# A change to a kernel

A Trainium2 kernel in Tile for eight cores. Each change is traced through the code before it is run; then its result is given, and at the end why.

## The inputs

From the reference program:

~~~python
D_MODEL = 2048
BATCH = 1
SEQ = 256
DEPTH = 1
CHUNK = 64
EPS = 1e-6
NEG_INF = -1e30
GMLP_BLOCK = 128
GMLP_GROUPS = 8
GMLP_WIDTH = 1024
GMLP_GROUP_DIM = GMLP_WIDTH // GMLP_GROUPS
ATT_HEADS = 16
ATT_HEAD_DIM = 64
ATT_WIDTH = ATT_HEADS * ATT_HEAD_DIM
LEFT_CHUNKS = 8
BAND = LEFT_CHUNKS + 1
MAX_REL = 256
N_BRANCH = 2
IN_COLS = 2 * GMLP_WIDTH + 3 * ATT_WIDTH + N_BRANCH * D_MODEL
N_GROUPS = 4
EXPERTS_PER_GROUP = 8
TOP_K = 2
D_EXPERT = 512
N_MOD = 6
kernel_name = 'hybrid_gmlp_bandattn_hmoe_adaln'
_drawn_inputs = setup_float32
def setup_float32(seed: int = 0) -> dict:
    key = jax.random.key(0)
    ks = jax.random.split(key, 24)
    f32 = jnp.float32
    L, D = DEPTH, D_MODEL
    def nrm(k, shape, scale):
        return jax.random.normal(k, shape, f32) * scale
    return {
        'x': nrm(ks[0], (BATCH, SEQ, D), 1.0),
        'c': nrm(ks[1], (BATCH, D), 1.0),
        'ada_w': nrm(ks[2], (L, D, N_MOD * D), 0.5 * D ** -0.5),
        'ada_b': nrm(ks[3], (L, N_MOD * D), 0.02),
        'norm1_g': 1.0 + nrm(ks[4], (L, D), 0.1),
        'w_in': nrm(ks[5], (L, D, IN_COLS), D ** -0.5),
        'gmlp_ln_g': 1.0 + nrm(ks[6], (L, GMLP_WIDTH), 0.1),
        'gmlp_ln_b': nrm(ks[7], (L, GMLP_WIDTH), 0.02),
        'gmlp_w_s': nrm(ks[8], (L, GMLP_GROUPS, GMLP_BLOCK, GMLP_BLOCK), GMLP_BLOCK ** -0.5),
        'gmlp_b_s': 1.0 + nrm(ks[9], (L, GMLP_GROUPS, GMLP_BLOCK), 0.1),
        'rel_bias': nrm(ks[10], (L, ATT_HEADS, 2 * MAX_REL + 1), 0.5),
        'w_branch_a': nrm(ks[11], (L, GMLP_WIDTH, D), GMLP_WIDTH ** -0.5),
        'w_branch_b': nrm(ks[12], (L, ATT_WIDTH, D), ATT_WIDTH ** -0.5),
        'w_out': nrm(ks[13], (L, D, D), D ** -0.5),
        'norm2_g': 1.0 + nrm(ks[14], (L, D), 0.1),
        'w_group': nrm(ks[15], (L, D, N_GROUPS), D ** -0.5),
        'w_expert': nrm(ks[16], (L, N_GROUPS, D, EXPERTS_PER_GROUP), D ** -0.5),
        'w1': nrm(ks[17], (L, N_GROUPS, EXPERTS_PER_GROUP, D, D_EXPERT), D ** -0.5),
        'w3': nrm(ks[18], (L, N_GROUPS, EXPERTS_PER_GROUP, D, D_EXPERT), D ** -0.5),
        'w2': nrm(ks[19], (L, N_GROUPS, EXPERTS_PER_GROUP, D_EXPERT, D), D_EXPERT ** -0.5),
        'final_g': 1.0 + nrm(ks[20], (D,), 0.1),
    }
def setup_float32(seed=0):
    import zlib
    import numpy as np
    out = dict(_drawn_inputs(seed))
    spreads = {}
    factors = {'ada_b': 2.756,
     'gmlp_ln_g': 4.019,
     'gmlp_ln_b': 30.306,
     'gmlp_b_s': 4.245,
     'rel_bias': 3.328}
    for name, (base, spread) in spreads.items():
        noise = np.random.default_rng([zlib.crc32(name.encode()), seed]).standard_normal(out[name].shape)
        drawn = base * np.exp(spread * noise) if base else spread * noise
        out[name] = jnp.asarray(drawn.astype(out[name].dtype))
    for name, factor in factors.items():
        out[name] = (out[name] * factor).astype(out[name].dtype)
    return out
def setup_inputs():
    return {k: jnp.asarray(v).astype(jnp.bfloat16) for k, v in setup_float32(0).items()}
~~~

## The kernel

This version passes the check below.

~~~python
import contextlib
import concourse.bass as bass
from concourse import mybir
from concourse.masks import make_identity
G = [list(range(8))]
F32 = mybir.dt.float32
BF = mybir.dt.bfloat16
ALU = mybir.AluOpType
AF = mybir.ActivationFunctionType
AX = mybir.AxisListType
EPS = 1e-6
DEPTH = 3
BUFS = 25
CAP = 128
NEG = -1e30
def input_shard_spec():
    ax = ("core_a", "core_b", "hbm")
    return {
        "c": (None, ax),
        "ada_w": (None, ax, None),
        "norm2_g": (None, ax),
        "gmlp_ln_g": (None, ax),
        "gmlp_ln_b": (None, ax),
        "gmlp_w_s": (None, ax, None, None),
        "gmlp_b_s": (None, ax, None),
        "rel_bias": (None, ax, None),
        "w_branch_a": (None, None, ax),
        "w_branch_b": (None, None, ax),
        "w_out": (None, None, ax),
        "w_group": (None, ax, None),
        "w_expert": (None, None, ax, None),
        "w1": (None, None, ax, None, None),
        "w3": (None, None, ax, None, None),
        "w2": (None, None, ax, None, None),
        "final_g": (ax,),
    }
class Stream:
    def __init__(self, tc, pool, bufs):
        self.tc, self.nc, self.pool, self.bufs = tc, tc.nc, pool, bufs
        self.srcs, self.tiles, self.used, self.gone, self.dmas = [], [], 0, set(), []
    def load(self, dst, src):
        d = self.nc.sync.dma_start(out=dst, in_=src)
        if len(self.dmas) >= DEPTH:
            self.tc.add_manual_dep(d.ins, self.dmas[-DEPTH].ins.name, mybir.DependencyInfo(mybir.DependencyClass.Sync, mybir.DependencyReason.DATA), reason="queue depth")
        self.dmas.append(d)
    def add(self, shape, src, cut=1):
        self.srcs.append((shape, src, cut))
        return len(self.srcs) - 1
    def pump(self):
        while len(self.tiles) < len(self.srcs) and len(self.tiles) < self.used + self.bufs:
            shape, src, cut = self.srcs[len(self.tiles)]
            t = self.pool.tile(shape, BF, name=f"w{len(self.tiles)}", tag="w")
            n = shape[1] // cut
            for i in range(cut):
                sl = slice(i * n, (i + 1) * n)
                self.load(t[:, sl], src[:, sl])
            self.tiles.append(t)
    def get(self, i):
        assert i < len(self.tiles), (i, len(self.tiles))
        return self.tiles[i]
    def done(self, i):
        self.gone.add(i)
        while self.used in self.gone:
            self.used += 1
        self.pump()
def kernel(tc, ins, outs):
    nc = tc.nc
    out = outs[0]
    pid = nc.sync.partition_id()
    pv = nc.vector.partition_id()
    V, A, P_, GP = nc.vector, nc.scalar, nc.tensor, nc.gpsimd
    ET = mybir.EngineType
    with contextlib.ExitStack() as st:
        wpool = st.enter_context(tc.tile_pool(name="w", bufs=BUFS))
        sb = st.enter_context(tc.tile_pool(name="sb", bufs=1))
        ps = st.enter_context(tc.tile_pool(name="ps", bufs=8, space=bass.MemoryType.PSUM))
        st.enter_context(tc.manual_schedule(engines={ET.SP, ET.PE, ET.DVE, ET.Activation}))
        def T(shape, dt=F32, name=None, bufs=1, tag=None):
            return sb.tile(shape, dt, name=name, tag=tag or name, bufs=bufs)
        def PS(shape, dt=F32, name="p"):
            return ps.tile(shape, dt, name=name, tag="ps")
        def xchg(dst, src, name, rearrange=None):
            with tc.collective(replica_groups=G, shared_outs=[dst], sems=1, stream=name) as cc:
                (recv,) = cc.sems
                kw = {"rearrange": "R p S f -> S p R f"} if rearrange else {"repeat": "R p f -> S p R f"}
                cc.remote_dma_broadcast_einops(dst, src, remote_sem=recv, **kw)
                cc.wait_inc(recv, 16, acquire=[dst])
        ws = Stream(tc, wpool, BUFS)
        x, ada, win = ins["x"], ins["ada_w"], ins["w_in"]
        xt = T([128, 2, 2048], BF, "xt", tag="b8", bufs=3)
        for tt in range(2):
            ws.load(xt[:, tt, :], x[0, tt * 128:(tt + 1) * 128, :])
        def adat(i):
            return ws.add([128, 2, 1024], ada[0, :, i * 1024:(i + 1) * 1024].rearrange("(k p) f -> p k f", p=128))
        def wcol(base):
            return ws.add([128, 16, 128], win[0, :, bass.ds(pid * 128 + base, 128)].rearrange("(k p) f -> p k f", p=128), 2)
        adaA = [adat(i) for i in range(4)]
        wv, wq, wk, wvb, wu = [wcol(b) for b in (1024, 2048, 3072, 4096, 0)]
        wgt = [ws.add([128, 8, 256], win[0, h * 1024:(h + 1) * 1024, bass.ds(pid * 256 + b, 256)].rearrange("(k p) f -> p k f", p=128))
               for b in (5120, 7168) for h in range(2)]
        wa = ws.add([128, 8, 256], ins["w_branch_a"][0].rearrange("(k p) f -> p k f", p=128))
        wb = ws.add([128, 8, 256], ins["w_branch_b"][0].rearrange("(k p) f -> p k f", p=128))
        wo = [ws.add([128, 8, 256], ins["w_out"][0, h * 1024:(h + 1) * 1024, :].rearrange("(k p) f -> p k f", p=128)) for h in range(2)]
        adaB = [adat(i) for i in range(4, 10)]
        adaC = [adat(i) for i in range(10, 12)]
        ew = []
        for g in range(4):
            w1t = [ws.add([128, 4, 512], ins["w1"][0, g, 0, h * 512:(h + 1) * 512, :].rearrange("(k p) f -> p k f", p=128)) for h in range(4)]
            w3t = [ws.add([128, 4, 512], ins["w3"][0, g, 0, h * 512:(h + 1) * 512, :].rearrange("(k p) f -> p k f", p=128)) for h in range(4)]
            w2t = [ws.add([128, 2048], ins["w2"][0, g, 0, h * 128:(h + 1) * 128, :]) for h in range(4)]
            ew.append((w1t, w3t, w2t))
        ws.pump()
        rows = T([116, 128], BF, "rows")
        crow = T([2, 128], BF, "crow")
        A.dma_start(out=crow[:], in_=ins["c"][0].rearrange("(n f) -> n f", f=128))
        A.dma_start(out=rows[0:96, :], in_=ins["ada_b"][0].rearrange("(n f) -> n f", f=128))
        A.dma_start(out=rows[96:112, :], in_=ins["norm1_g"][0].rearrange("(n f) -> n f", f=128))
        A.dma_start(out=rows[112:114, :], in_=ins["norm2_g"][0].rearrange("(n f) -> n f", f=128))
        idf = T([128, 128], F32, "idf")
        make_identity(nc, idf[:])
        mhalf = T([128, 2], F32, "mhalf")
        GP.memset(mhalf[:], -0.5)
        one1 = T([128, 1], F32, "one1")
        V.memset(one1[:], 1.0)
        wsrc = T([128, 512], BF, "wsrc")
        V.memset(wsrc[:], 0.0)
        onesb = T([128, 128], BF, "onesb")
        V.memset(onesb[:], 1.0)
        onesf = T([128, 128], F32, "onesf")
        V.memset(onesf[:], 1.0)
        idb = T([128, 128], BF, "idb")
        V.tensor_copy(idb[:], idf[:])
        dum = T([128, 1], F32, "dum")
        A.activation(dum[:], one1[:], AF.Gelu)
        def rsqrt(dst, src):
            GP.tensor_tensor(out=dst, in0=src, in1=mhalf[:], op=ALU.pow)
        def warm(n):
            p = PS([128, 512], F32, "warm")
            for _ in range(n):
                P_.matmul(p[:], lhsT=wsrc[:, 0:128], rhs=wsrc[:], start=True, stop=True)
        pcT = PS([128, 2], BF, "pcT")
        P_.transpose(pcT[:], crow[:], idb[0:2, 0:2])
        th = T([128, 2], F32, "th")
        A.activation(th[:], pcT[:], AF.Tanh, scale=0.5)
        ch = T([128, 2], F32, "ch")
        V.tensor_scalar(ch[:], pcT[:], 0.5, None, op0=ALU.mult)
        cs = T([128, 2], BF, "cs")
        V.scalar_tensor_tensor(cs[:], in0=th[:], scalar=1.0, in1=ch[:], op0=ALU.add, op1=ALU.mult)
        rp = PS([128, 116], BF, "rp")
        P_.transpose(rp[:], rows[:], idb[0:116, 0:116])
        vecs = T([128, 116], F32, "vecs")
        V.tensor_copy(vecs[:, 0:114], rp[:, 0:114])
        ab8 = T([128, 96], F32, "ab8")
        V.tensor_scalar(ab8[:], vecs[:, 0:96], 0.125, None, op0=ALU.mult)
        ss = T([128, 2], F32, "ss")
        scr = T([128, 2048], BF, "scr", tag="b4", bufs=5)
        scr1 = T([128, 2048], BF, "scr1", tag="b4", bufs=5)
        scr2 = T([128, 256], BF, "scr2")
        A.activation(scr[:], xt[:, 0, :], AF.Square, accum_out=ss[:, 0:1])
        V.scalar_tensor_tensor(scr1[:], in0=xt[:, 1, :], scalar=1.0, in1=xt[:, 1, :], op0=ALU.mult, op1=ALU.mult, accum_out=ss[:, 1:2])
        rin = T([128, 2], F32, "rin")
        V.tensor_scalar(rin[:], ss[:], 1.0 / 2048, EPS, op0=ALU.mult, op1=ALU.add)
        rstd1 = T([128, 2], F32, "rstd1")
        rsqrt(rstd1[:], rin[:])
        xn = T([128, 2, 2048], BF, "xn", tag="b8", bufs=3)
        for tt in range(2):
            V.tensor_scalar(xn[:, tt, :], xt[:, tt, :], rstd1[:, tt:tt + 1], None, op0=ALU.mult)
        xo = T([128, 2, 256], BF, "xo")
        V.tensor_copy(xo[:], xt[:, :, bass.ds(pv * 256, 256)])
        psA = PS([128, 32], F32, "psA")
        def mvA(i):
            w = ws.get(adaA[i])
            for j in range(8):
                m = i * 8 + j
                for k in range(2):
                    P_.matmul(psA[:, m:m + 1], lhsT=w[:, k, j * 128:(j + 1) * 128], rhs=cs[:, k:k + 1], start=k == 0, stop=k == 1)
            ws.done(adaA[i])
        hT0 = T([128, 16, 256], BF, "hT0", tag="b8", bufs=3)
        def xposes(q):
            tp = PS([128, 4, 256], BF, "tp")
            for j in range(4):
                for tt in range(2):
                    k = q * 4 + j
                    P_.transpose(tp[:, j, tt * 128:(tt + 1) * 128], xn[:, tt, k * 128:(k + 1) * 128], idb[:])
            if q % 2:
                A.copy(hT0[:, q * 4:q * 4 + 4, :], tp[:])
            else:
                V.tensor_copy(hT0[:, q * 4:q * 4 + 4, :], tp[:])
        mvA(0)
        mvA(1)
        mvA(2)
        xposes(0)
        xposes(1)
        mvA(3)
        mAs = T([128, 32], F32, "mAs")
        V.tensor_tensor(out=mAs[:], in0=psA[:], in1=ab8[:, 0:32], op=ALU.add)
        xposes(2)
        xposes(3)
        mAr = T([128, 8, 32], F32, "mAr")
        xchg(mAr[:], mAs[:], "modA")
        wsp = T([128, 128], BF, "wsp")
        GP.dma_start(out=wsp[:], in_=ins["gmlp_w_s"][0, 0])
        lng = T([128, 128], BF, "lng")
        GP.dma_start(out=lng[:], in_=ins["gmlp_ln_g"][0].partition_broadcast(128))
        lnb = T([128, 128], BF, "lnb")
        GP.dma_start(out=lnb[:], in_=ins["gmlp_ln_b"][0].partition_broadcast(128))
        H = T([128, 2, 2, 128], BF, "H")
        rb = ins["rel_bias"][0, 0:2, :]
        GP.dma_start(out=H[:], in_=bass.AP(rb.tensor, rb.offset + 129, [[1, 128], [513, 2], [128, 2], [1, 128]]))
        bsb = T([128, 128], BF, "bsb")
        GP.dma_start(out=bsb[:], in_=ins["gmlp_b_s"][0, 0].partition_broadcast(128))
        J = T([128, 128], BF, "J")
        GP.memset(J[:], 0.0)
        GP.affine_select(out=J[:], in_=J[:], compare_op=ALU.not_equal, fill=1.0, base=-127, pattern=[[1, 128]], channel_multiplier=1)
        U = T([128, 128], BF, "U")
        GP.memset(U[:], 1.0)
        GP.affine_select(out=U[:], in_=U[:], compare_op=ALU.is_gt, fill=0.0, base=0, pattern=[[1, 128]], channel_multiplier=-1)
        iot = T([128, 128], BF, "iot")
        GP.iota(iot[:], pattern=[[1, 128]], base=1, channel_multiplier=0, allow_small_or_imprecise_dtypes=True)
        warm(8)
        mA = T([128, 32], F32, "mA")
        V.tensor_reduce(out=mA[:], in_=mAr[:].rearrange("p r f -> p f r"), axis=AX.X, op=ALU.add)
        A1 = T([128, 16], F32, "A1")
        V.scalar_tensor_tensor(A1[:], in0=mA[:, 16:32], scalar=1.0, in1=vecs[:, 96:112], op0=ALU.add, op1=ALU.mult)
        hT = T([128, 16, 256], BF, "hT", tag="b8", bufs=3)
        for k in range(16):
            if k % 4 == 3:
                A.activation(hT[:, k, :], hT0[:, k, :], AF.Identity, bias=mA[:, k:k + 1], scale=A1[:, k:k + 1])
            else:
                V.tensor_scalar(hT[:, k, :], hT0[:, k, :], A1[:, k:k + 1], mA[:, k:k + 1], op0=ALU.mult, op1=ALU.add)
        def tokmajor(wi):
            w = ws.get(wi)
            p = PS([128, 2, 128], F32, "ptm")
            for tt in range(2):
                for k in range(16):
                    P_.matmul(p[:, tt, :], lhsT=hT[:, k, tt * 128:(tt + 1) * 128], rhs=w[:, k, :], start=k == 0, stop=k == 15)
            ws.done(wi)
            return p
        def chmajor(wi):
            w = ws.get(wi)
            p = PS([128, 256], F32, "pcm")
            for k in range(16):
                P_.matmul(p[:], lhsT=w[:, k, :], rhs=hT[:, k, :], start=k == 0, stop=k == 15)
            ws.done(wi)
            return p
        pv_ = tokmajor(wv)
        vg = T([128, 2, 128], F32, "vg")
        lst = T([128, 2, 2], F32, "lst")
        for tt in range(2):
            A.activation(vg[:, tt, :], pv_[:, tt, :], AF.Gelu, accum_out=lst[:, tt, 0:1])
            V.scalar_tensor_tensor(scr2[:, 0:128], in0=vg[:, tt, :], scalar=1.0, in1=vg[:, tt, :], op0=ALU.mult, op1=ALU.mult, accum_out=lst[:, tt, 1:2])
        A.activation(dum[:], one1[:], AF.Exp)
        lsr = T([128, 8, 4], F32, "lsr")
        xchg(lsr[:], lst[:].rearrange("p a b -> p (a b)"), "ln")
        V.memset(H[0:64, :, 0, 0:64], NEG)
        pq = chmajor(wq)
        qT = T([128, 256], BF, "qT")
        V.tensor_scalar(qT[:], pq[:], 0.125, None, op0=ALU.mult)
        pk = chmajor(wk)
        kT = T([128, 256], BF, "kT")
        V.tensor_copy(kT[:], pk[:])
        SC = []
        for h in range(2):
            hs = slice(h * 64, h * 64 + 64)
            sc = PS([128, 384], F32, "sc")
            for i, (q, kk, off) in enumerate(((0, 0, 0), (1, 0, 1), (1, 1, 0))):
                reg = sc[:, i * 128:(i + 1) * 128]
                P_.matmul(reg, lhsT=qT[hs, q * 128:(q + 1) * 128], rhs=kT[hs, kk * 128:(kk + 1) * 128], start=True, stop=False)
                P_.matmul(reg, lhsT=H[:, h, off, :], rhs=J[:], start=False, stop=True)
            SC.append(sc)
        nmx = T([128, 2, 2], F32, "nmx")
        sme = T([128, 2, 2], F32, "sme")
        pex = T([128, 2, 384], BF, "pex")
        prb = T([128, 2, 384], BF, "prb")
        QS = ((0, slice(0, 128)), (1, slice(128, 384)))
        for h in range(2):
            for qt, sl in QS:
                V.tensor_reduce(out=nmx[:, h, qt:qt + 1], in_=SC[h][:, sl], axis=AX.X, op=ALU.max, negate=True)
                A.activation(pex[:, h, sl], SC[h][:, sl], AF.Exp, bias=nmx[:, h, qt:qt + 1], accum_out=sme[:, h, qt:qt + 1])
        pvb = tokmajor(wvb)
        vb = T([128, 2, 128], BF, "vb")
        A.copy(vb[:], pvb[:])
        for h in range(2):
            V.reciprocal(sme[:, h, :], sme[:, h, :])
            for qt, sl in QS:
                V.tensor_scalar(prb[:, h, sl], pex[:, h, sl], sme[:, h, qt:qt + 1], None, op0=ALU.mult)
        ls = T([128, 2, 2], F32, "ls")
        V.tensor_reduce(out=ls[:].rearrange("p a b -> p (a b)"), in_=lsr[:].rearrange("p r f -> p f r"), axis=AX.X, op=ALU.add)
        V.tensor_scalar(ls[:], ls[:], 1.0 / 1024, None, op0=ALU.mult)
        mu2 = T([128, 2], F32, "mu2")
        V.tensor_tensor(out=mu2[:], in0=ls[:, :, 0], in1=ls[:, :, 0], op=ALU.mult)
        var = T([128, 2], F32, "var")
        V.scalar_tensor_tensor(var[:], in0=ls[:, :, 1], scalar=EPS, in1=mu2[:], op0=ALU.add, op1=ALU.subtract)
        V.tensor_scalar(var[:], var[:], EPS, None, op0=ALU.max)
        rstdl = T([128, 2], F32, "rstdl")
        rsqrt(rstdl[:], var[:])
        pT = T([128, 2, 3, 128], BF, "pT")
        for h in range(2):
            tpp = PS([128, 3, 128], BF, "tpp")
            for i in range(3):
                P_.transpose(tpp[:, i, :], prb[:, h, i * 128:(i + 1) * 128], idb[:])
            if h:
                A.copy(pT[:, h], tpp[:])
            else:
                V.tensor_copy(pT[:, h], tpp[:])
        vn = T([128, 2, 128], BF, "vn")
        vt = T([128, 2, 128], F32, "vt")
        for tt in range(2):
            V.tensor_scalar(vt[:, tt, :], vg[:, tt, :], ls[:, tt, 0:1], rstdl[:, tt:tt + 1], op0=ALU.subtract, op1=ALU.mult)
        GP.tensor_tensor(out=vt[:], in0=vt[:], in1=lng[:].unsqueeze(1).to_broadcast([128, 2, 128]), op=ALU.mult)
        GP.tensor_tensor(out=vn[:], in0=vt[:], in1=lnb[:].unsqueeze(1).to_broadcast([128, 2, 128]), op=ALU.add)
        pu = chmajor(wu)
        ug = T([128, 256], F32, "ug")
        A.activation(ug[:], pu[:], AF.Gelu)
        yb = T([128, 256], BF, "yb")
        py = PS([128, 256], F32, "py")
        for h in range(2):
            hs = slice(h * 64, h * 64 + 64)
            P_.matmul(py[hs, 0:128], lhsT=vb[:, 0, hs], rhs=pT[:, h, 0, :], start=True, stop=True)
            P_.matmul(py[hs, 128:256], lhsT=vb[:, 0, hs], rhs=pT[:, h, 1, :], start=True, stop=False)
            P_.matmul(py[hs, 128:256], lhsT=vb[:, 1, hs], rhs=pT[:, h, 2, :], start=False, stop=True)
        V.tensor_copy(yb[:], py[:])
        ybr = T([128, 8, 256], BF, "ybr", tag="b4", bufs=5)
        xchg(ybr[:], yb[:], "yb")
        wtp = PS([128, 128], BF, "wtp")
        P_.transpose(wtp[:], wsp[:], idb[:])
        WT = T([128, 128], BF, "WT")
        V.tensor_copy(WT[:], wtp[:])
        V.memset(WT[64:128, 0:64], 0.0)
        pm = PS([128, 2, 128], F32, "pm")
        for nb in range(2):
            P_.matmul(pm[:, nb, :], lhsT=vn[:, nb, :], rhs=WT[:], start=True, stop=True)
        ya = T([128, 256], BF, "ya")
        yt = T([128, 2, 128], F32, "yt")
        V.tensor_tensor(out=yt[:], in0=pm[:], in1=bsb[:].unsqueeze(1).to_broadcast([128, 2, 128]), op=ALU.add)
        V.tensor_tensor(out=ya[:], in0=yt[:].rearrange("p a b -> p (a b)"), in1=ug[:], op=ALU.mult)
        yar = T([128, 8, 256], BF, "yar", tag="b4", bufs=5)
        xchg(yar[:], ya[:], "ya")
        Wr = T([128, 2, 36], BF, "Wr")
        GP.dma_start(out=Wr[:, :, 0:4], in_=ins["w_group"][0].rearrange("(k p) f -> p k f", p=128))
        for g in range(4):
            GP.dma_start(out=Wr[:, :, 4 + 8 * g:12 + 8 * g], in_=ins["w_expert"][0, g].rearrange("(k p) f -> p k f", p=128))
        fgb = T([128, 256], BF, "fgb")
        GP.dma_start(out=fgb[:], in_=ins["final_g"][:].partition_broadcast(128))
        tg = T([128, 4, 256], F32, "tg", tag="b4", bufs=5)
        for gi in range(2):
            wA, wB = ws.get(wgt[gi * 2]), ws.get(wgt[gi * 2 + 1])
            pg = PS([128, 2, 256], F32, "pg")
            for dt in range(2):
                for k in range(16):
                    P_.matmul(pg[:, dt, :], lhsT=(wA, wB)[k // 8][:, k % 8, dt * 128:(dt + 1) * 128], rhs=hT[:, k, :], start=k == 0, stop=k == 15)
            A.activation(tg[:, gi * 2:gi * 2 + 2, :], pg[:], AF.Tanh, scale=0.5)
            ws.done(wgt[gi * 2])
            ws.done(wgt[gi * 2 + 1])
        def branch(w, yr, dt):
            p = PS([128, 256], F32, "pb")
            for k in range(8):
                P_.matmul(p[:], lhsT=w[:, k, dt * 128:(dt + 1) * 128], rhs=yr[:, k, :], start=k == 0, stop=k == 7)
            return p
        t1 = T([128, 2, 256], F32, "t1")
        t2 = T([128, 2, 256], F32, "t2")
        pre = T([128, 512], BF, "pre")
        for dt in range(2):
            p = branch(ws.get(wb), ybr, dt)
            V.scalar_tensor_tensor(t1[:, dt, :], in0=tg[:, 2 + dt, :], scalar=1.0, in1=p[:], op0=ALU.add, op1=ALU.mult)
        ws.done(wb)
        for dt in range(2):
            p = branch(ws.get(wa), yar, dt)
            V.scalar_tensor_tensor(t2[:, dt, :], in0=tg[:, dt, :], scalar=1.0, in1=p[:], op0=ALU.add, op1=ALU.mult)
            V.tensor_tensor(out=pre[:, dt * 256:(dt + 1) * 256], in0=t1[:, dt, :], in1=t2[:, dt, :], op=ALU.add)
        ws.done(wa)
        prer = T([128, 8, 512], BF, "prer", tag="b8", bufs=3)
        xchg(prer[:], pre[:], "pre")
        xoT = T([128, 2, 256], F32, "xoT")
        pxo = PS([128, 2, 256], BF, "pxo")
        for dt in range(2):
            for tt in range(2):
                P_.transpose(pxo[:, dt, tt * 128:(tt + 1) * 128], xo[:, tt, dt * 128:(dt + 1) * 128], idb[:])
        V.tensor_copy(xoT[:], pxo[:])
        def modB(tiles, m0, np_, name):
            pb_ = PS([128, 8, np_ * 2], F32, "ps" + name)
            for i, ti in enumerate(tiles):
                w = ws.get(ti)
                for j in range(8):
                    m = i * 8 + j
                    part, s, dt = m // 16, (m % 16) // 2, m % 2
                    for k in range(2):
                        P_.matmul(pb_[:, s, part * 2 + dt:part * 2 + dt + 1], lhsT=w[:, k, j * 128:(j + 1) * 128], rhs=cs[:, k:k + 1], start=k == 0, stop=k == 1)
                ws.done(ti)
            snd = T([128, 8, np_ * 2], F32, name + "s")
            V.tensor_tensor(out=snd[:].rearrange("p s (a t) -> p s a t", t=2), in0=pb_[:].rearrange("p s (a t) -> p s a t", t=2),
                            in1=ab8[:, m0:m0 + 16 * np_].rearrange("p (a s t) -> p s a t", s=8, t=2), op=ALU.add)
            rcv = T([128, 8, np_ * 2], F32, name + "r")
            xchg(rcv[:], snd[:], name, True)
            return rcv
        def modB2(rcv, np_, name):
            m = T([128, np_ * 2], F32, name)
            V.tensor_reduce(out=m[:], in_=rcv[:].rearrange("p r f -> p f r"), axis=AX.X, op=ALU.add)
            return m
        def wout(dt):
            p = PS([128, 256], F32, "po")
            for k in range(16):
                P_.matmul(p[:], lhsT=ws.get(wo[k // 8])[:, k % 8, dt * 128:(dt + 1) * 128],
                          rhs=prer[:, k // 2, (k % 2) * 256:(k % 2) * 256 + 256], start=k == 0, stop=k == 15)
            return p
        rB = modB(adaB, 32, 3, "mB")
        po = [wout(dt) for dt in range(2)]
        ws.done(wo[0])
        ws.done(wo[1])
        mB = modB2(rB, 3, "mB")
        g1h = T([128, 2], F32, "g1h")
        V.tensor_scalar(g1h[:], mB[:, 0:2], 0.5, None, op0=ALU.mult)
        A2 = T([128, 2], F32, "A2")
        V.scalar_tensor_tensor(A2[:], in0=mB[:, 4:6], scalar=1.0, in1=vecs[:, 112:114], op0=ALU.add, op1=ALU.mult)
        WrA = T([128, 2, 36], BF, "WrA")
        B2b = T([128, 2, 128], BF, "B2b")
        for dt in range(2):
            V.tensor_scalar(WrA[:, dt, :], Wr[:, dt, :], A2[:, dt:dt + 1], None, op0=ALU.mult)
            V.tensor_scalar(B2b[:, dt, :], onesf[:], mB[:, 2 + dt:3 + dt], None, op0=ALU.mult)
        lgs = T([128, 110], F32, "lgs")
        x2T = T([128, 2, 256], F32, "x2T")
        x2b = T([128, 2, 256], BF, "x2b")
        sq = T([128, 2, 256], BF, "sq")
        for dt in range(2):
            V.scalar_tensor_tensor(x2T[:, dt, :], in0=po[dt][:], scalar=g1h[:, dt:dt + 1], in1=xoT[:, dt, :], op0=ALU.mult, op1=ALU.add)
            A.copy(x2b[:, dt, :], x2T[:, dt, :])
            V.tensor_tensor(out=sq[:, dt, :], in0=x2T[:, dt, :], in1=x2T[:, dt, :], op=ALU.mult)
        pc = PS([128, 36], F32, "pc")
        for dt in range(2):
            P_.matmul(pc[:], lhsT=B2b[:, dt, :], rhs=Wr[:, dt, :], start=dt == 0, stop=dt == 1)
        A.copy(lgs[:, 74:110], pc[:])
        pl = PS([128, 2, 37], F32, "pl")
        for tt in range(2):
            for dt in range(2):
                P_.matmul(pl[:, tt, 0:36], lhsT=x2b[:, dt, tt * 128:(tt + 1) * 128], rhs=WrA[:, dt, :], start=dt == 0, stop=dt == 1)
            for dt in range(2):
                P_.matmul(pl[:, tt, 36:37], lhsT=sq[:, dt, tt * 128:(tt + 1) * 128], rhs=onesb[:, 0:1], start=dt == 0, stop=dt == 1)
        V.tensor_copy(lgs[:, 0:74], pl[:].rearrange("p a b -> p (a b)"))
        lgr = T([128, 8, 110], F32, "lgr")
        xchg(lgr[:], lgs[:], "lg")
        px2 = PS([128, 2, 256], F32, "px2")
        for tt in range(2):
            for dt in range(2):
                P_.transpose(px2[:, tt, dt * 128:(dt + 1) * 128], x2T[:, dt, tt * 128:(tt + 1) * 128], idf[:])
        x2 = T([128, 2, 256], F32, "x2")
        A.copy(x2[:], px2[:])
        A.activation(dum[:], one1[:], AF.Exp)
        rC = modB(adaC, 80, 1, "mC")
        warm(8)
        lg = T([128, 110], F32, "lg")
        V.tensor_reduce(out=lg[:], in_=lgr[:].rearrange("p r f -> p f r"), axis=AX.X, op=ALU.add)
        lgv = lg[:, 0:74].rearrange("p (t f) -> p t f", t=2)
        rin2 = T([128, 2], F32, "rin2")
        V.tensor_scalar(rin2[:], lgv[:, :, 36], 1.0 / 2048, EPS, op0=ALU.mult, op1=ALU.add)
        rstd2 = T([128, 2], F32, "rstd2")
        rsqrt(rstd2[:], rin2[:])
        L = T([128, 2, 36], F32, "L")
        xs = T([128, 2, 256], BF, "xs")
        for tt in range(2):
            V.scalar_tensor_tensor(L[:, tt, :], in0=lgv[:, tt, 0:36], scalar=rstd2[:, tt:tt + 1], in1=lg[:, 74:110], op0=ALU.mult, op1=ALU.add)
            A.activation(xs[:, tt, :], x2[:, tt, :], AF.Copy, scale=rstd2[:, tt:tt + 1])
        gmx = T([128, 2, 1], F32, "gmx")
        V.tensor_reduce(out=gmx[:], in_=L[:, :, 0:4], axis=AX.X, op=ALU.max)
        pen = T([128, 2, 4], F32, "pen")
        V.tensor_tensor(out=pen[:], in0=L[:, :, 0:4], in1=gmx[:].to_broadcast([128, 2, 4]), op=ALU.is_ge)
        V.tensor_scalar(pen[:], pen[:], 1.0, 1e30, op0=ALU.subtract, op1=ALU.mult)
        em = T([128, 2, 4, 8], F32, "em")
        V.tensor_tensor(out=em[:], in0=L[:, :, 4:36].rearrange("p t (g e) -> p t g e", g=4), in1=pen[:].unsqueeze(3).to_broadcast([128, 2, 4, 8]), op=ALU.add)
        top = T([128, 2, 8], F32, "top")
        emf = em[:].rearrange("p t g e -> p t (g e)")
        for tt in range(2):
            V.max(out=top[:, tt, :], in_=emf[:, tt, :])
        sel = T([128, 2, 32], F32, "sel")
        V.tensor_tensor(out=sel[:], in0=emf, in1=top[:, :, 1:2].to_broadcast([128, 2, 32]), op=ALU.is_ge)
        selR = T([128, 2, 8], BF, "selR")
        V.tensor_reduce(out=selR[:], in_=sel[:].rearrange("p t (g e) -> p t e g", g=4), axis=AX.X, op=ALU.max)
        pp = PS([128, 16], F32, "pp")
        selRf = selR[:].rearrange("p t e -> p (t e)")
        P_.matmul(pp[:, 0:8], lhsT=U[:], rhs=selRf[:, 0:8], start=True, stop=True)
        P_.matmul(pp[:, 8:16], lhsT=U[:], rhs=selRf[:, 8:16], start=True, stop=False)
        P_.matmul(pp[:, 8:16], lhsT=onesb[:], rhs=selRf[:, 0:8], start=False, stop=True)
        pn = PS([128, 8], F32, "pn")
        P_.matmul(pn[:], lhsT=onesb[:], rhs=selRf[:, 0:8], start=True, stop=False)
        P_.matmul(pn[:], lhsT=onesb[:], rhs=selRf[:, 8:16], start=False, stop=True)
        posm = T([128, 16], F32, "posm")
        V.scalar_tensor_tensor(posm[:], in0=pp[:], scalar=1.0, in1=selRf, op0=ALU.add, op1=ALU.mult)
        Pm = T([128, 2, 8, 128], BF, "Pm", tag="b4", bufs=5)
        for hf in range(2):
            for tt in range(2):
                for r in range(hf * 4, hf * 4 + 4):
                    V.tensor_scalar(Pm[:, tt, r, :], iot[:], posm[:, tt * 8 + r:tt * 8 + r + 1], None, op0=ALU.is_equal)
        xd = T([128, 8, 2, 128], BF, "xd", tag="b4", bufs=5)
        for hf in range(2):
            for dt in range(2):
                p = PS([128, 4, 128], F32, "pd")
                for tt in range(2):
                    P_.matmul(p[:].rearrange("p a b -> p (a b)"), lhsT=xs[:, tt, dt * 128:(dt + 1) * 128],
                              rhs=Pm[:, tt, hf * 4:hf * 4 + 4, :].rearrange("p a b -> p (a b)"), start=tt == 0, stop=tt == 1)
                if dt:
                    A.activation(xd[:, hf * 4:hf * 4 + 4, dt, :], p[:], AF.Identity, bias=mB[:, 2 + dt:3 + dt], scale=A2[:, dt:dt + 1])
                else:
                    V.tensor_scalar(xd[:, hf * 4:hf * 4 + 4, dt, :], p[:], A2[:, dt:dt + 1], mB[:, 2 + dt:3 + dt], op0=ALU.mult, op1=ALU.add)
        XT = T([128, 8, 256], BF, "XT", tag="b4", bufs=5)
        xchg(XT[:], xd[:].rearrange("p s a b -> p s (a b)"), "xd", True)
        most = T([128, 1], F32, "most")
        V.tensor_reduce(out=most[:], in_=pn[:], axis=AX.X, op=ALU.max)
        mosti = T([128, 1], mybir.dt.int32, "mosti")
        V.tensor_copy(mosti[:], most[:])
        mC = modB2(rC, 1, "mC")
        def gate2(name):
            dg = T([128, 2, 128], F32, "dg" + name)
            g = T([128, 256], F32, "g2b" + name)
            p = PS([128, 256], F32, "pg2")
            for dt in range(2):
                V.tensor_scalar(dg[:, dt, :], idf[:], mC[:, dt:dt + 1], None, op0=ALU.mult)
                P_.matmul(p[:, dt * 128:(dt + 1) * 128], lhsT=onesf[:], rhs=dg[:, dt, :], start=True, stop=True)
            V.tensor_copy(g[:], p[:])
            return g
        E = T([128, 2, 36], F32, "E")
        V.tensor_tensor(out=E[:, :, 0:32], in0=emf, in1=top[:, :, 0:1].to_broadcast([128, 2, 32]), op=ALU.subtract)
        V.tensor_tensor(out=E[:, :, 32:36], in0=L[:, :, 0:4], in1=gmx[:].to_broadcast([128, 2, 4]), op=ALU.subtract)
        A.activation(E[:], E[:], AF.Exp)
        A.activation(dum[:], one1[:], AF.Silu)
        den = T([128, 2, 2], F32, "den")
        V.tensor_reduce(out=den[:, :, 1:2], in_=E[:, :, 32:36], axis=AX.X, op=ALU.add)
        V.tensor_tensor(out=E[:, :, 0:32], in0=E[:, :, 0:32], in1=sel[:], op=ALU.mult)
        V.tensor_reduce(out=den[:, :, 0:1], in_=E[:, :, 0:32], axis=AX.X, op=ALU.add)
        wgt_ = T([128, 2, 1], F32, "wgt_")
        V.tensor_tensor(out=wgt_[:], in0=den[:, :, 0:1], in1=den[:, :, 1:2], op=ALU.mult)
        V.reciprocal(wgt_[:], wgt_[:])
        cmb = T([128, 2, 32], F32, "cmb")
        V.tensor_tensor(out=cmb[:], in0=E[:, :, 0:32], in1=wgt_[:].to_broadcast([128, 2, 32]), op=ALU.mult)
        cmo = T([128, 2, 4, 1], BF, "cmo")
        V.tensor_copy(cmo[:], cmb[:].rearrange("p t (g e) -> p t g e", g=4)[:, :, :, bass.ds(pv, 1)])
        Po = T([128, 2, 1, 128], BF, "Po")
        V.tensor_copy(Po[:], Pm[:, :, bass.ds(pv, 1), :])
        def spill():
            room = [T([128, 2, 2048], BF, f"room{i}", tag="b8", bufs=3) for i in range(3)]
            def W(i, n):
                return room[i // 2][:, i % 2, :].rearrange("p (a b) -> p a b", a=n)
            wi = 0
            io2 = T([128, 128], F32, "io2")
            GP.iota(io2[:], pattern=[[1, 128]], base=CAP + 1, channel_multiplier=0, allow_small_or_imprecise_dtypes=True)
            Pm2 = W(0, 16).rearrange("p (t r) f -> p t r f", t=2)
            for tt in range(2):
                for r in range(8):
                    V.tensor_scalar(Pm2[:, tt, r, :], io2[:], posm[:, tt * 8 + r:tt * 8 + r + 1], None, op0=ALU.is_equal)
            xd2 = W(1, 16).rearrange("p (r t) f -> p r t f", r=8)
            for hf in range(2):
                for dt in range(2):
                    p = PS([128, 4, 128], F32, "pd2")
                    for tt in range(2):
                        P_.matmul(p[:].rearrange("p a b -> p (a b)"), lhsT=xs[:, tt, dt * 128:(dt + 1) * 128],
                                  rhs=Pm2[:, tt, hf * 4:hf * 4 + 4, :].rearrange("p a b -> p (a b)"), start=tt == 0, stop=tt == 1)
                    V.tensor_scalar(xd2[:, hf * 4:hf * 4 + 4, dt, :], p[:], A2[:, dt:dt + 1], mB[:, 2 + dt:3 + dt], op0=ALU.mult, op1=ALU.add)
            XT2 = W(2, 8)
            xchg(XT2, xd2.rearrange("p s a b -> p s (a b)"), "xd2", True)
            Po2 = T([128, 2, 1, 128], BF, "Po2")
            V.tensor_copy(Po2[:], Pm2[:, :, bass.ds(pv, 1), :])
            pcw2 = PS([128, 4], F32, "pcw2")
            for tt in range(2):
                P_.matmul(pcw2[:], lhsT=Po2[:, tt, 0, :], rhs=cmo[:, tt, :, 0], start=tt == 0, stop=tt == 1)
            cw2 = T([128, 4], F32, "cw2")
            V.tensor_copy(cw2[:], pcw2[:])
            PT2 = W(3, 16).rearrange("p (r t) f -> p r t f", r=8)
            for q in range(2):
                tp2 = PS([128, 4, 2, 128], BF, "tp3")
                for r in range(4):
                    for tt in range(2):
                        P_.transpose(tp2[:, r, tt, :], Pm2[:, tt, q * 4 + r, :], idb[:])
                V.tensor_copy(PT2[:, q * 4:q * 4 + 4], tp2[:])
            Y2 = [PS([128, 512], F32, f"Z{n}") for n in range(4)]
            for g in range(4):
                pu2 = []
                for w in ("w1", "w3"):
                    p = PS([128, 512], F32, "up2")
                    for h in range(4):
                        t = W(4 + wi % 2, 4)
                        wi += 1
                        GP.dma_start(out=t, in_=ins[w][0, g, 0, h * 512:(h + 1) * 512, :].rearrange("(k p) f -> p k f", p=128))
                        for j in range(4):
                            k = h * 4 + j
                            P_.matmul(p[:], lhsT=XT2[:, k // 2, (k % 2) * 128:(k % 2) * 128 + 128], rhs=t[:, j, :], start=k == 0, stop=k == 15)
                    pu2.append(p)
                sa2 = T([128, 512], F32, "sa", bufs=2)
                A.activation(sa2[:], pu2[0][:], AF.Silu)
                act2 = T([128, 512], BF, "act", bufs=2)
                V.scalar_tensor_tensor(act2[:], in0=pu2[1][:], scalar=cw2[:, g:g + 1], in1=sa2[:], op0=ALU.mult, op1=ALU.mult)
                tpa = PS([128, 4, 128], BF, "tpa2")
                for j in range(4):
                    P_.transpose(tpa[:, j, :], act2[:, j * 128:(j + 1) * 128], idb[:])
                aT2 = T([128, 4, 128], BF, "aT", bufs=2)
                V.tensor_copy(aT2[:], tpa[:])
                for k in range(4):
                    t = W(4 + wi % 2, 1)[:, 0, :]
                    wi += 1
                    GP.dma_start(out=t, in_=ins["w2"][0, g, 0, k * 128:(k + 1) * 128, :])
                    for n in range(4):
                        P_.matmul(Y2[n][:], lhsT=aT2[:, k, :], rhs=t[:, n * 512:(n + 1) * 512], start=g == 0 and k == 0, stop=g == 3 and k == 3)
            ysd2 = W(1, 8)
            for n in range(4):
                V.tensor_copy(ysd2[:, 2 * n:2 * n + 2, :].rearrange("p a b -> p (a b)"), Y2[n][:])
            yrv2 = W(2, 8)
            xchg(yrv2, ysd2, "y2", True)
            g2 = gate2("s")
            z2 = T([128, 256], F32, "z2")
            for tt in range(2):
                pz2 = PS([128, 256], F32, "pz2")
                for r in range(8):
                    P_.matmul(pz2[:], lhsT=PT2[:, r, tt, :], rhs=yrv2[:, r, :], start=r == 0, stop=r == 7)
                V.tensor_tensor(out=z2[:], in0=pz2[:], in1=g2[:], op=ALU.mult)
                V.tensor_tensor(out=x2[:, tt, :], in0=x2[:, tt, :], in1=z2[:], op=ALU.add)
        full = nc.values_load(mosti[0:1, 0:1], min_val=0, max_val=256)
        with tc.If(full > CAP):
            spill()
        warm(4)
        Y = [PS([128, 512], F32, f"Y{n}") for n in range(4)]
        for g in range(4):
            w1t, w3t, w2t = ew[g]
            def up(wt, name):
                p = PS([128, 512], F32, name)
                for k in range(16):
                    P_.matmul(p[:], lhsT=XT[:, k // 2, (k % 2) * 128:(k % 2) * 128 + 128], rhs=ws.get(wt[k // 4])[:, k % 4, :], start=k == 0, stop=k == 15)
                    if k % 4 == 3:
                        ws.done(wt[k // 4])
                return p
            pa1 = up(w1t, "pa1")
            sa = T([128, 512], F32, "sa", bufs=2)
            A.activation(sa[:], pa1[:], AF.Silu)
            if g == 0:
                pcw = PS([128, 4], F32, "pcw")
                for tt in range(2):
                    P_.matmul(pcw[:], lhsT=Po[:, tt, 0, :], rhs=cmo[:, tt, :, 0], start=tt == 0, stop=tt == 1)
                cw = T([128, 4], F32, "cw")
                V.tensor_copy(cw[:], pcw[:])
                PT = T([128, 8, 2, 128], BF, "PT", tag="b4", bufs=5)
                for q in range(2):
                    tp2 = PS([128, 4, 2, 128], BF, "tp2")
                    for r in range(4):
                        for tt in range(2):
                            P_.transpose(tp2[:, r, tt, :], Pm[:, tt, q * 4 + r, :], idb[:])
                    V.tensor_copy(PT[:, q * 4:q * 4 + 4], tp2[:])
                g2b = gate2("")
            act = T([128, 512], BF, "act", bufs=2)
            aT = T([128, 4, 128], BF, "aT", bufs=2)
            def flip(hf):
                tpa = PS([128, 2, 128], BF, "tpa")
                for j in range(2):
                    P_.transpose(tpa[:, j, :], act[:, hf * 256 + j * 128:hf * 256 + (j + 1) * 128], idb[:])
                A.copy(aT[:, hf * 2:hf * 2 + 2, :], tpa[:])
            def down(k):
                w = ws.get(w2t[k])
                for n in range(4):
                    P_.matmul(Y[n][:], lhsT=aT[:, k, :], rhs=w[:, n * 512:(n + 1) * 512], start=g == 0 and k == 0, stop=g == 3 and k == 3)
                ws.done(w2t[k])
            for hf in range(2):
                sl = slice(hf * 256, hf * 256 + 256)
                pb1 = PS([128, 256], F32, "pb1")
                for k in range(16):
                    if hf and k == 9:
                        flip(0)
                    P_.matmul(pb1[:], lhsT=XT[:, k // 2, (k % 2) * 128:(k % 2) * 128 + 128], rhs=ws.get(w3t[k // 4])[:, k % 4, sl], start=k == 0, stop=k == 15)
                V.scalar_tensor_tensor(act[:, sl], in0=pb1[:], scalar=cw[:, g:g + 1], in1=sa[:, sl], op0=ALU.mult, op1=ALU.mult)
            for w in w3t:
                ws.done(w)
            down(0)
            flip(1)
            for k in range(1, 4):
                down(k)
        ysd = T([128, 8, 256], BF, "ysd", tag="b4", bufs=5)
        for n in range(4):
            (V.tensor_copy if n % 2 else A.copy)(ysd[:, 2 * n:2 * n + 2, :].rearrange("p a b -> p (a b)"), Y[n][:])
        warm(8)
        yrv = T([128, 8, 256], BF, "yrv", tag="b4", bufs=5)
        xchg(yrv[:], ysd[:], "y", True)
        x3 = T([128, 2, 256], F32, "x3")
        ot = T([128, 2, 8, 256], BF, "ot", tag="b8", bufs=3)
        FR = []
        for tt in range(2):
            pz = PS([128, 256], F32, "pz")
            for r in range(8):
                P_.matmul(pz[:], lhsT=PT[:, r, tt, :], rhs=yrv[:, r, :], start=r == 0, stop=r == 7)
            fin = T([128, 129], F32, f"fin{tt}")
            V.tensor_tensor(out=x3[:, tt, :], in0=pz[:], in1=g2b[:], op=ALU.mult)
            V.tensor_tensor(out=x3[:, tt, :], in0=x3[:, tt, :], in1=x2[:, tt, :], op=ALU.add)
            A.activation(scr2[:], x3[:, tt, :], AF.Square, accum_out=fin[:, 128:129])
            V.tensor_tensor(out=fin[:, 0:128].bitcast(BF), in0=x3[:, tt, :], in1=fgb[:], op=ALU.mult)
            finr = T([128, 8, 129], F32, f"finr{tt}", tag="b8", bufs=3)
            xchg(finr[:], fin[:], f"fin{tt}")
            FR.append(finr)
        for tt in range(2):
            finr = FR[tt]
            sf = T([128, 2], F32, f"sf{tt}")
            V.tensor_reduce(out=sf[:, 0:1], in_=finr[:, :, 128:129].rearrange("p r f -> p f r"), axis=AX.X, op=ALU.add)
            V.tensor_scalar(sf[:, 0:1], sf[:, 0:1], 1.0 / 2048, EPS, op0=ALU.mult, op1=ALU.add)
            GP.tensor_tensor(out=sf[:, 1:2], in0=sf[:, 0:1], in1=mhalf[:, 0:1], op=ALU.pow)
            V.tensor_scalar(ot[:, tt], finr[:, :, 0:128].bitcast(BF), sf[:, 1:2], None, op0=ALU.mult)
            nc.sync.dma_start(out=out[0, tt * 128:(tt + 1) * 128, :], in_=ot[:, tt].rearrange("p r f -> p (r f)"))
~~~

## The check

Each version is built for the chip and then run in the instruction-level simulator with its race detector on. The run must end, and the outputs must be finite and agree with the reference within bounds. A version can fail by a data race, a semaphore race, a deadlock, NaN or inf, wrong values, a read of memory that it has not written, or a refusal by the build. The simulator fills memory that was never written with NaN and refuses most reads of bytes that still belong to an earlier tile. Tile gives a tile its slot at its first write; tiles of one tag take their slots in the order in which the code first writes them, while other ready work may be reordered; a deadlock over slots is found when the kernel is built. The race detector takes semaphore waits and drains, with what follows from them, as order. Queue order serves between TensorE's matmuls and transposes, except in the row-tile case below; on another engine it does not order a compute instruction's write after an earlier compute instruction's read, whatever the distance. It also counts as data races, when nothing orders them, two engines on one PSUM bank and 32-partition quadrant, reads included; two matmuls from different row tiles of one tiling mode into one bank and quadrant; and two Pool instructions in which different Q7 cores both read or both write the same 16 partitions, the cores being counted from each operand's start partition. A wait on an engine's compute instruction covers its earlier compute instructions. Most reads of SBUF or PSUM bytes last written under another tensor's name are refused, padding included.

## Change 1, to the kernel above

~~~diff
--- before.py
+++ after.py
@@ -2,6 +2,7 @@
 import concourse.bass as bass
 from concourse import mybir
 from concourse.masks import make_identity
+from concourse.replica_groups import CoreAddress, get_dma_mask_from_physical, logical_to_physical_core_id
 G = [list(range(8))]
 F32 = mybir.dt.float32
 BF = mybir.dt.bfloat16
@@ -85,6 +86,22 @@
                 kw = {"rearrange": "R p S f -> S p R f"} if rearrange else {"repeat": "R p f -> S p R f"}
                 cc.remote_dma_broadcast_einops(dst, src, remote_sem=recv, **kw)
                 cc.wait_inc(recv, 16, acquire=[dst])
+        def to_rank0(dst, src, name):
+            A.copy(dst[:, 0], src[:])
+            with tc.collective(replica_groups=G, shared_outs=[dst[:]], sems=1, stream=name) as cc:
+                (recv,) = cc.sems
+                for arm in tc.SwitchCoreId([ET.Pool], n=128):
+                    r = arm.logical % 8
+                    base = arm.logical - r
+                    phys = [logical_to_physical_core_id(base + i, arm.node_id_4) for i in range(8)]
+                    if r:
+                        to = CoreAddress.from_physical(phys[0])
+                        cc.remote_dma(dst[:, r], src[:], remote_sem=recv, pid=to.pnc, routing_id=to.rid,
+                                      dma_engine_mask=get_dma_mask_from_physical(phys[r], phys[0]))
+                    else:
+                        cc.wait_entry_barrier(synchronizes=[dst[:]])
+                        inc = sum(get_dma_mask_from_physical(phys[i], phys[0]).bit_count() for i in range(1, 8))
+                        cc.wait_inc(recv, inc, acquire=[dst[:]])
         ws = Stream(tc, wpool, BUFS)
         x, ada, win = ins["x"], ins["ada_w"], ins["w_in"]
         xt = T([128, 2, 2048], BF, "xt", tag="b8", bufs=3)
@@ -686,7 +703,7 @@
             A.activation(scr2[:], x3[:, tt, :], AF.Square, accum_out=fin[:, 128:129])
             V.tensor_tensor(out=fin[:, 0:128].bitcast(BF), in0=x3[:, tt, :], in1=fgb[:], op=ALU.mult)
             finr = T([128, 8, 129], F32, f"finr{tt}", tag="b8", bufs=3)
-            xchg(finr[:], fin[:], f"fin{tt}")
+            to_rank0(finr, fin, f"fin{tt}")
             FR.append(finr)
         for tt in range(2):
             finr = FR[tt]
~~~

### Trace

1. The hunks.
   - Hunk 1 imports `CoreAddress`, `get_dma_mask_from_physical` and `logical_to_physical_core_id`. It touches no memory.
   - Hunk 2 adds `to_rank0`: a ScalarE copy into `dst[:, 0]`, one collective with one semaphore `recv`, and a Pool switch over the core id. Arms with r from 1 to 7 send; the arm with r = 0 waits.
   - Hunk 3 replaces `xchg(finr[:], fin[:], ...)` by `to_rank0(finr, fin, ...)`, for tt = 0 and tt = 1. The tiles are `finr0` and `finr1`, [128, 8, 129] fp32 under tag `b8` with three slots, and `fin0` and `fin1`, [128, 129] fp32. No PSUM bank changes.

2. Hunk 1: is each import used? All three names appear inside `to_rank0`. Whether that module exports them is not printed, so nothing follows from it either way.

3. Hunk 2, the copy: is `A.copy(dst[:, 0], src[:])` legal? Source and target are both [128, 129] fp32 in SBUF, which ScalarE may read and write. Columns 0 to 127 of `fin` hold pairs of bf16 written through `.bitcast(BF)`, read here as fp32. The upper bf16 of a pair supplies the fp32 exponent, so an ordinary nonzero product is an ordinary fp32 number and an fp32-to-fp32 copy keeps it. Only a zero or subnormal upper half would make a subnormal word; for real products of `x3` and `fgb` that is improbable.
   Who writes the source? Column 128 comes from the Square's `accum_out` and columns 0 to 127 from `V.tensor_tensor(out=fin[:, 0:128].bitcast(BF), ...)`. Both are tracked writes that stand before the copy, and the copy waits on VectorE by a tile dependency.

4. Can the copy's place on the ScalarE queue make a cycle? The order there becomes Square(0), copy(0), Square(1), copy(1). Copy(0) waits for VectorE's two products and the add between them of tt = 0, the second product being the final gain. Those wait on PE and on Square's other output, and on nothing later in ScalarE's queue. The first write of `finr0` is now this copy. It needs a `b8` slot whose earlier owner is released. Earlier owners are `xt`, `xn`, `hT0`, `hT`, `prer` and the three `room` tiles of the conditional block, all with readers before this place. `finr0`, `finr1` and then `ot` take three slots, as many as the pool has. No cycle shows.

5. Sends, by hand. For r = 1: `cc.remote_dma(dst[:, 1], src[:], ...)` with the target `phys[0]`, so core 0's `finr[:, 1]` receives core 1's `fin`. For r = 4, core 0's `finr[:, 4]`. For r = 7, core 0's `finr[:, 7]`. Each is 129 fp32, that is 516 bytes per partition, equal to the target's row. For r = 0 there is no send; slice 0 on core 0 is its own copy. After this, core 0 holds all eight slices in rank order.

6. Does core 0's wait match the increments? The sender r uses the mask `get_dma_mask_from_physical(phys[r], phys[0])`, and the receiver sums `.bit_count()` of the same call for i from 1 to 7. The two agree if a remote DMA increments once per engine of its mask. The page on DMA says that each participating engine's last descriptor posts an increment after its data, which fits a count by mask. Only the full sum is awaited, so all seven sends have landed. The `stream` names `fin0` and `fin1` are separate, as before. How the library treats the entry barrier in the sending arms is not printed; core 0 calls `wait_entry_barrier` explicitly.

7. What do the other seven cores receive? Take core 1. Its arm issues one send whose target is core 0. No arm anywhere names core 1 as target: `to = CoreAddress.from_physical(phys[0])` is the same for every r. So on core 1 the only write to `finr0` is `A.copy(dst[:, 0], src[:])`, which fills [:, 0, :]. Slices 1 to 7 get no write under that name. It also puts core 1's own data in slice 0, where core 0's belongs. The middle core 4 and the last core 7 behave alike.

8. Does core 1 read those slices? The consumer after the loop is outside any core switch and runs on all cores: `V.tensor_reduce(out=sf[:, 0:1], in_=finr[:, :, 128:129].rearrange("p r f -> p f r"), ...)`. It takes column 128 of all eight slices, so seven of eight elements per partition were not written under `finr0`. Then `V.tensor_scalar(ot[:, tt], finr[:, :, 0:128].bitcast(BF), ...)` reads columns 0 to 127 of all eight slices too. No guard limits these to core 0, and the store to `out` runs everywhere.

9. What lies in those bytes? `finr0` takes 8 × 129 × 4 = 4128 bytes per partition of a `b8` slot. All three slots were filled over 8192 bytes by `xt`, `xn` and `hT0`, and later `hT` and `prer` in two of them. So the bytes are not fresh NaN filling; they were last written under another tensor's name. The check refuses such a read. Listing `dst` in `shared_outs` declares that peers may write it, but no peer write arrives on core 1.

10. Could only the output of core 0 count? That would excuse the wrong `out` values elsewhere, but the refusal is of the read itself. It comes at the reduce, before any output is compared. Were the refusal absent, `sf` on core 1 would be computed from old bf16 words, and the result would be wrong or not finite.

11. Is the reuse of `fin` safe? The sources `fin0` and `fin1` have their own tags and are not written again, so a send still in flight reads stable bytes.

12. Weighing. On core 0 the gather looks complete. On cores 1 to 7, slices 1 to 7 of `finr0` are never written, on every schedule, and are read unconditionally by the reduce for tt = 0. That is met before any wrong output can be compared. A disagreement about the entry barrier in the sending arms remains an unseen, lesser risk. The forecast is a refused read of bytes that still belong to an earlier `b8` tile; wrong values would follow only if that read were let through.

Verdict before the run: it reads memory that it has not written, or goes out of bounds (chance of passing: 10 in 100).

### Result

The version read memory that it had not written, or went out of bounds.

~~~text
concourse.bass_interp.WorkerFailure: Worker process crashed during simulation: 3 (exit code 1), 5 (exit code 1), 6 (exit code 1), 7 (exit code 1), 8 (exit code 1)
Worker 3 raised RuntimeError: Attempt to read data for sbuf tensor finr0_2008 (id: 230) accessed memory that's potentially conflicting with
- prer_768 (line 80, id: 114)
(The other workers' errors are in this exception's `raised`, and on stderr.)
~~~

## Why change 1 failed

Another version passed the same check. Against the failing version:

~~~diff
--- before.py
+++ after.py
@@ -99,6 +99,7 @@
                         cc.remote_dma(dst[:, r], src[:], remote_sem=recv, pid=to.pnc, routing_id=to.rid,
                                       dma_engine_mask=get_dma_mask_from_physical(phys[r], phys[0]))
                     else:
+                        cc.wait_entry_barrier(synchronizes=[dst[:]])
                         cc.wait_entry_barrier(synchronizes=[dst[:]])
                         inc = sum(get_dma_mask_from_physical(phys[i], phys[0]).bit_count() for i in range(1, 8))
                         cc.wait_inc(recv, inc, acquire=[dst[:]])
@@ -631,6 +632,9 @@
         with tc.If(full > CAP):
             spill()
         warm(4)
+        FR = [T([128, 8, 129], F32, f"finr{tt}", tag="b8", bufs=3) for tt in range(2)]
+        for finr in FR:
+            GP.memset(finr[:], 0.0)
         Y = [PS([128, 512], F32, f"Y{n}") for n in range(4)]
         for g in range(4):
             w1t, w3t, w2t = ew[g]
@@ -692,7 +696,6 @@
         xchg(yrv[:], ysd[:], "y", True)
         x3 = T([128, 2, 256], F32, "x3")
         ot = T([128, 2, 8, 256], BF, "ot", tag="b8", bufs=3)
-        FR = []
         for tt in range(2):
             pz = PS([128, 256], F32, "pz")
             for r in range(8):
@@ -702,9 +705,8 @@
             V.tensor_tensor(out=x3[:, tt, :], in0=x3[:, tt, :], in1=x2[:, tt, :], op=ALU.add)
             A.activation(scr2[:], x3[:, tt, :], AF.Square, accum_out=fin[:, 128:129])
             V.tensor_tensor(out=fin[:, 0:128].bitcast(BF), in0=x3[:, tt, :], in1=fgb[:], op=ALU.mult)
-            finr = T([128, 8, 129], F32, f"finr{tt}", tag="b8", bufs=3)
+            finr = FR[tt]
             to_rank0(finr, fin, f"fin{tt}")
-            FR.append(finr)
         for tt in range(2):
             finr = FR[tt]
             sf = T([128, 2], F32, f"sf{tt}")
~~~

On seven of the eight cores nothing writes most of `finr0`. Every sending arm has the target `phys[0]`, so only rank 0 receives. Elsewhere the sole write is `A.copy(dst[:, 0], src[:])`, which fills one slice of eight. Yet after the join every core runs `V.tensor_reduce(out=sf[:, 0:1], in_=finr[:, :, 128:129]...` and then scales all eight slices. Likely the reduce is the refused read, being the first to touch slices 1 to 7; the message names no instruction. The `b8` slot was last written as `prer`, 8 × 512 × 2 = 8192 bytes per partition, which covers all 4128 bytes of `finr0`; hence `prer_768` in the message. The rule is the check's: most reads of bytes last written under another tensor's name are refused. In the passing kernel `xchg` pushed every slice to every core.

The repair's `GP.memset(finr[:], 0.0)`, on tiles created before the loop, gives all bytes a writer. It only silences the refusal: off rank 0, slices 1 to 7 stay zero and slice 0 holds the core's own `fin`. That this passes suggests that only rank 0's output is compared. Without the memset, on a chip (not run) those cores would compute from old bytes of earlier `b8` tiles, while rank 0's gather is complete by the code. The second `wait_entry_barrier` does not bear on this.

The trace in hindsight. The forecast was right. Steps 7 to 9 decided it: one target for all sends, an unconditional read, and a slot last written under another name; the message confirms `prer`. The sizes recount: 516, 4128 and 8192 bytes. Step 4 is false where it has the products wait on "Square's other output": they read `pz`, `g2b`, `x2`, `x3` and `fgb`, and nothing there reads `scr2`; the no-cycle finding stands without it. Step 12's doubt about the sending arms' entry barrier is settled for the simulator: the repair leaves those arms as they were and passes. The wrong values that steps 10 and 12 put behind the refusal remain off rank 0 in the passing version, with zeros for old bytes, and did not fail it. Step 6 took the increment count per mask from a general page.

To carry over. When an all-to-all exchange becomes a gather to one rank, list for every other rank which slices of the receive tile still get a writer, and check whether the consumer after the join still reads all of them on all ranks.
